# A change to a kernel

A Trainium2 kernel in raw Bass for eight cores. Each change is traced through the code before it is run; then its result is given, and at the end why.

## The inputs

From the reference program:

~~~python
D_MODEL = 1024
BATCH = 1
SEQ = 512
DEPTH = 1
N_MEM = 256
EPS = 1e-6
D_RNN = D_MODEL
LRU_BLOCKS = 8
LRU_BLOCK = D_RNN // LRU_BLOCKS
LRU_C = 8.0
CONV_W = 4
FOX_HEADS = 8
FOX_HEAD_DIM = D_MODEL // FOX_HEADS
D_FOX = FOX_HEADS * FOX_HEAD_DIM
Q_BLOCK = 128
MEM_HEADS = 4
MEM_HEAD_DIM = D_MODEL // MEM_HEADS
D_MEMATT = MEM_HEADS * MEM_HEAD_DIM
N_BRANCH = 3
D_FF = 4 * D_MODEL
OFF_LRU = 0
OFF_Q = OFF_LRU + D_RNN
OFF_K = OFF_Q + D_FOX
OFF_V = OFF_K + D_FOX
OFF_MQ = OFF_V + D_FOX
OFF_GATE = OFF_MQ + D_MEMATT
OFF_F = OFF_GATE + N_BRANCH * D_MODEL
N_IN = OFF_F + FOX_HEADS
kernel_name = 'hybrid_rglru_fox_memory_block'
_drawn_inputs = setup_inputs
def setup_inputs(seed: int = 0) -> dict:
    key = jax.random.key(seed)
    ks = jax.random.split(key, 26)
    f32 = jnp.float32
    def nrm(k, shape, fan_in):
        return jax.random.normal(k, shape, f32) * (fan_in ** -0.5)
    def gain(k):
        return 1.0 + 0.02 * jax.random.normal(k, (DEPTH, D_MODEL), f32)
    def small(k, shape):
        return 0.01 * jax.random.normal(k, shape, f32)
    a_c = jax.random.uniform(ks[8], (DEPTH, D_RNN), f32, minval=0.9, maxval=0.999)
    a0 = a_c ** (1.0 / LRU_C)
    lru_lambda = jnp.log(a0) - jnp.log1p(-a0)
    return {
        'x': jax.random.normal(ks[0], (BATCH, SEQ, D_MODEL), f32),
        'mem': jax.random.normal(ks[1], (BATCH, N_MEM, D_MODEL), f32),
        'g_mix_pre': gain(ks[2]),
        'w_in': nrm(ks[3], (DEPTH, D_MODEL, N_IN), D_MODEL),
        'conv_w': nrm(ks[4], (DEPTH, CONV_W, D_RNN), CONV_W),
        'conv_b': small(ks[5], (DEPTH, D_RNN)),
        'w_r': nrm(ks[6], (DEPTH, LRU_BLOCKS, LRU_BLOCK, LRU_BLOCK), LRU_BLOCK),
        'b_r': small(ks[7], (DEPTH, LRU_BLOCKS, LRU_BLOCK)),
        'w_i': nrm(ks[9], (DEPTH, LRU_BLOCKS, LRU_BLOCK, LRU_BLOCK), LRU_BLOCK),
        'b_i': small(ks[10], (DEPTH, LRU_BLOCKS, LRU_BLOCK)),
        'lru_lambda': lru_lambda,
        'b_f': jax.random.uniform(ks[11], (DEPTH, FOX_HEADS), f32, minval=1.0, maxval=6.0),
        'g_mem': gain(ks[12]),
        'w_mem_kv': nrm(ks[13], (DEPTH, D_MODEL, 2 * D_MEMATT), D_MODEL),
        'b_gate': small(ks[14], (DEPTH, N_BRANCH, D_MODEL)),
        'w_pa': nrm(ks[15], (DEPTH, D_RNN, D_MODEL), D_RNN),
        'w_pb': nrm(ks[16], (DEPTH, D_FOX, D_MODEL), D_FOX),
        'w_pc': nrm(ks[17], (DEPTH, D_MEMATT, D_MODEL), D_MEMATT),
        'w_o': nrm(ks[18], (DEPTH, D_MODEL, D_MODEL), D_MODEL),
        'g_mix_post': gain(ks[19]),
        'g_mlp_pre': gain(ks[20]),
        'w_up': nrm(ks[21], (DEPTH, D_MODEL, D_FF), D_MODEL),
        'w_down': nrm(ks[22], (DEPTH, D_FF, D_MODEL), D_FF),
        'g_mlp_post': gain(ks[23]),
    }
def setup_inputs(seed=0):
    import zlib
    import numpy as np
    out = dict(_drawn_inputs(seed))
    spreads = {}
    factors = {'g_mix_pre': 3.254,
     'b_r': 64.0,
     'b_i': 64.0,
     'g_mem': 8.0,
     'b_gate': 24.585,
     'g_mix_post': 10.343,
     'g_mlp_pre': 43.203,
     'g_mlp_post': 61.891,
     'conv_b': 8.0}
    for name, (base, spread) in spreads.items():
        noise = np.random.default_rng([zlib.crc32(name.encode()), seed]).standard_normal(out[name].shape)
        drawn = base * np.exp(spread * noise) if base else spread * noise
        out[name] = __import__('jax').numpy.asarray(drawn.astype(out[name].dtype))
    for name, factor in factors.items():
        out[name] = (out[name] * factor).astype(out[name].dtype)
    return out
~~~

## The kernel

This version passes the check below. Parts that the changes do not touch are left out, as marked.

~~~python
import itertools
from contextlib import ExitStack
import numpy as np
import concourse.bass as bass
import concourse.mybir as mybir
F32 = mybir.dt.float32
F32R = mybir.dt.float32r
ALU = mybir.AluOpType
ACT = mybir.ActivationFunctionType
AX = mybir.AxisListType
NCORES = 8
P = 128
T = 512
OWN = T // NCORES
NT = T // P
D = 1024
KD = D // P
HALF = D // 2
NM = 256
MT = NM // P
HEADS = 8
MEM_HEADS = 4
CONV_W = 4
EPS = 1e-6
LRU_C = 8.0
OFF_Q, OFF_K, OFF_V, OFF_MQ = D, 2 * D, 3 * D, 4 * D
OFF_GATE = 5 * D
OFF_F = 8 * D
FOX_SCALE = float(D // HEADS) ** -0.5
MEM_SCALE = float(D // MEM_HEADS) ** -0.5
MASKED = -1e30
LOG1P_TERMS = (1 / 15, 1 / 13, 1 / 11, 1 / 9, 1 / 7, 1 / 5, 1 / 3)
def four(name):
    return [(name, i) for i in range(4)]
UPS, DOWNS = ("up0", "up1", "up2", "up3"), ("dn0", "dn1", "dn2", "dn3")
BESIDE = four("q")[2:] + four("mq") + four("gc") + four("ga")
BESIDE_LRU = [BESIDE[b:b + 1] if b < 2 else BESIDE[2 * b - 2:2 * b] for b in range(KD)]
SLOTS = four("q")[:2]
for _b in range(KD):
    SLOTS += [("lru", _b)] + BESIDE_LRU[_b]
SLOTS += [("gb", 0), ("wmk", 0), ("gb", 1)] + four("wmk")[1:] + [("gb", 2)] + four("pa") + [("gb", 3)]
SLOTS += four("wmv") + four("wk") + four("pc") + four("wv") + four("pb") + four("wo")
SLOTS += four("up0") + four("up1") + four("up2") + four("dn0") + four("up3") + four("dn1") + four("dn2") + four("dn3")
NUMBER = {key: n for n, key in enumerate(SLOTS)}
LRU_SLOTS = [n for n, key in enumerate(SLOTS) if key[0] == "lru"]
STREAMED = [n for n, key in enumerate(SLOTS) if key[0] != "lru"]
STREAM_ROW = {n: j for j, n in enumerate(STREAMED)}
FREE_AT_FIRST = -1.0
LATE_BUFFERS = {8: NUMBER["pa", 3] + 0.5, 9: NUMBER["pa", 3] + 0.5, 10: NUMBER["pc", 1] + 0.5, 11: NUMBER["pc", 1] + 0.5,
                12: NUMBER["pc", 2] + 0.5, 13: NUMBER["pc", 3] + 0.5, 14: NUMBER["pc", 3] + 0.5, 15: NUMBER["pc", 3] + 0.5,
                16: NUMBER["wv", 3] + 0.5, 17: NUMBER["wv", 3] + 0.5}
def assign(numbers, free_at):
    buffer, since = {}, {}
    for n in numbers:
        buffer[n] = min(free_at, key=lambda b: (free_at[b], b))
        since[n] = free_at[buffer[n]]
        free_at[buffer[n]] = n
    return buffer, since
BUFFER, SINCE = assign(STREAMED, {b: LATE_BUFFERS.get(b, FREE_AT_FIRST) for b in range(18)})
LRU_RAWS = 3
LRU_BUFFER, LRU_SINCE = assign(LRU_SLOTS, {b: FREE_AT_FIRST for b in range(LRU_RAWS)})
SINCE.update(LRU_SINCE)
LOAD_ORDER = sorted((n for n in range(len(SLOTS)) if n not in LRU_SLOTS[LRU_RAWS:]), key=lambda n: (SINCE[n], n))
RAW_BUFS = 1 + max(BUFFER.values())
USES = {n: sum(BUFFER[m] == BUFFER[n] for m in BUFFER if m < n) + 1 for n in BUFFER}
GEMMS = ("q", "mq", "gc", "ga", "gb", "pa", "pc", "pb", "wo")
BANK = {g: n % 2 for n, g in enumerate(GEMMS)}
GATES, BRANCHES = ("gc", "ga", "gb"), ("pa", "pc", "pb")
NATS = ("q", "mq", "yc")
NAT_BANK = (2, 3, 7)
WMK_BANK = (4, 5, 6, 7)
WMV_BANK = 4
WK_BANK = (2, 3, 1)
S_BANK = (4, 5, 6, 7)
MG_BANK = (2, 3)
U2_BANK = (4, 5)
UP_BANK = (2, 3, 2, 3)
HID_BANK = (4, 5, 4, 5)
DN_BANK = 1
SUM_BANK, SQUARE_BANK = 6, 7
FILL_BANK = 1
FILL = {"post": 2, "first_sum": 9, "second_sum": 4, "turned": 4}
SCAN_BATCHES = ((0, 1), (2, 3), (4, 5), (6, 7))
LRU_RING = 4
STEPS = [("norm", 0), ("gain", 0), ("norm", 1), ("turn", 0), ("own", 0), ("norm", 2), ("turn", 1), ("high_low", 0), ("norm", 3)]
STEPS += [("turn", 2), ("high_low", 1), ("q", 0), ("turn", 3), ("high_low", 2), ("split", 0), ("high_low", 3), ("params", 0)]
STEPS += [("q", 1), ("split", 1)]
for _b in range(KD):
    STEPS += [("lru", _b)] + {2: [("nat_turn", "q")], 4: [("nat_turn", "mq")]}.get(_b, [])
    STEPS += [("split", _b + 2)] if _b + 2 < KD else []
# ... lines 91 to 96 left out
    STEPS += {1: [("nat", "q")], 2: [("mem_norms", 0)], 3: [("nat", "mq")], 5: [("gate", "gc")],
              7: [("gate", "ga")]}.get(_b, [])
STEPS += [("turn", 4), ("high_low", 4), ("lru_gates", KD - 1), ("gb", 0), ("wmk", 0), ("mem_q", 0), ("turn", 5), ("roots", 3), ("gb", 1)]
STEPS += [("wmk", 1), ("mem_q", 1), ("high_low", 5), ("wmk", 2), ("states", 3), ("wmk", 3), ("mem_q", 2), ("mem_q", 3), ("gb", 2)]
STEPS += [("mem_scores", 0)] + four("pa")[:3] + [("mem_hl", 0), ("mem_hl", 1), ("mem_turn", 0), ("pa", 3), ("branch", "pa")]
STEPS += [("mem_mix", i) for i in range(4)] + [("gb", 3), ("gate", "gb"), ("decay", 0)] + four("wmv") + [("wk", 0), ("nat", "yc")]
STEPS += [("wk", 1), ("nat_turn", "yc"), ("scores", 0), ("wk", 2), ("scores", 1), ("wk", 3), ("scores", 2), ("scores", 3)]
STEPS += four("pc")[:2] + [("u_hl", j) for j in range(NT)]
STEPS += [("prob_turn", b) for b in range(3)] + [("pc", 2), ("prob_turn", 3), ("pc", 3)]
STEPS += [("mix", 0), ("mix", 1), ("branch", "pc")] + [("mix", k) for k in range(2, KD)]
# ... lines 107 to 114 left out
GAIN_BANK = 6
TURN_BANK = (4, 2, 6, 4, 2, 2)
X_TILE = (3, 0, 1, 2)
CW, CB, BR, BI, LAM = 0, 4, 5, 6, 7
N_COLS = LAM + 1
N_PARAMS = N_COLS * KD + KD * HEADS + NT * HEADS + NT + NCORES
class Link:
    def __init__(self, eng, sem):
        self.eng, self.sem, self.n = eng, sem, 0
    def __call__(self, ins):
        self.n += 1
        ins.then_inc(self.sem, 1)
        self.eng.wait_ge(self.sem, self.n)
def build_program():
    nc = bass.Bass("TRN2", target_bir_lowering=False)
    dram = lambda name, shape: nc.dram_tensor(name, shape, F32, kind="ExternalInput").ap()
# ... lines 131 to 140 left out
    y_out = nc.dram_tensor("y", [P, HALF], F32, kind="ExternalOutput").ap()
    ctx = ExitStack()
    with ctx:
        KB = 1024
        base = -(-nc.sbuf_base // 32) * 32
        ctx.enter_context(nc.sbuf_tensor("arena", [P, 206 * 256], F32))
        def at(name, kib, shape, dt=F32):
            return nc.alloc_sbuf_tensor_at(name, [P] + shape, dt, offset=base + int(kib * KB))
        def sem(name):
            return ctx.enter_context(nc.semaphore(name))
        RAW, LRU_W, LRU_HI, UT, U, F, PR, XC, XCT, RR, GATE, OWNST, YA, YC, YB, QT, MQT, NAT, MERGED, CONST = (
            0, 64, 72, 80, 112, 128, 160, 168, 170, 174, 176, 182, 184, 186, 188, 190, 192, 194, 198, 200)
        SLOT_AT = [RAW + 8 * b for b in range(8)] + [LRU_W, LRU_HI, U, U + 8, PR, F, F + 8, UT + 24, F + 16, F + 24]
        raw = [at(f"raw{b}", kib, [2 * D]) for b, kib in enumerate(SLOT_AT)]
        LRU_AT = (LRU_W, LRU_W + 4, YC)
# ... lines 156 to 166 left out
        nat = [at(f"nat{n}", NAT + 2 * n, [HALF]) for n in range(2)]
        mem_in = at("mem_in", F + 24, [MT, D])
        memT = at("memT", LRU_W, [2, KD, NM], F32R)
        mem_hl = at("mem_hl", LRU_W, [2, MT, D], F32R)
# ... lines 171 to 180 left out
        RING_AT = [F + 6 * s for s in range(LRU_RING)]
        lru_t = [at(f"lru_t{s}", kib, [T]) for s, kib in enumerate(RING_AT)]
        lru_x = [at(f"lru_x{s}", kib + 2, [T]) for s, kib in enumerate(RING_AT)]
        lru_a = [at(f"lru_a{s}", kib + 4, [T]) for s, kib in enumerate(RING_AT)]
        tri = at("tri", PR, [T])
        head_of = at("head_of", XCT + 2, [T])
        head_of_r = at("head_of_r", XCT + 2, [T], F32R)
        valid_row = at("valid_row", RR, [T])
        c_hi = at("c_hi", XCT, [T], F32R)
        c_lo = at("c_lo", RR, [T], F32R)
        f_row = at("f_row", XCT, [T])
        fox_q = at("fox_q", F, [2, KD, T], F32R)
        fox_p = at("fox_p", PR, [4, T])
        fox_pT = at("fox_pT", F, [2, NT, T], F32R)
        fox_mixed = at("fox_mixed", F + 16, [KD, T])
        gate = at("gate", GATE, [3, HALF])
        ya = at("ya", YA, [KD, OWN])
        yb = at("yb", YB, [KD, OWN])
        yc = at("yc", YC, [KD, OWN])
# ... lines 200 to 207 left out
        branch = at("branch", UT + 4, [HALF])
# ... lines 209 to 213 left out
        pair = at("pair", CONST + 0.75, [P])
        causal = at("causal", CONST + 1.25, [OWN])
        params = at("params", CONST + 5.25, [N_PARAMS])
        ends = list(itertools.accumulate((0, N_COLS * KD, KD * HEADS, NT * HEADS, NT, NCORES)))
        cols, wf_raw, bf, valid_col, keep = (params[:, a:b] for a, b in itertools.pairwise(ends))
# ... lines 219 to 221 left out
        NSP = KD + NT * HEADS
        soft = at("soft", CONST + 2.75, [7, NSP])
        decay = at("decay", CONST + 4.1875, [NT, HEADS])
        slope = at("slope", CONST + 4.3125, [2, KD])
        stat = at("stat", CONST + 4.375, [4, 16])
        eps = stat[:, 0, 15:16]
        rows = at("rows", CONST + 4.625, [4, 8])
        ps = ctx.enter_context(nc.psum_tensor("ps", [P, 8, HALF], F32))
# ... lines 230 to 232 left out
        act_link, dve_link, pool_link = sem("act_link"), sem("dve_link"), sem("pool_link")
# ... lines 234 to 241 left out
        wf_hi, wf_lo, f_done, f_copied, f_turned, slope_ready, soft_in, soft_exp, decay_ready = (
            sem("wf_hi"), sem("wf_lo"), sem("f_done"), sem("f_copied"), sem("f_turned"), sem("slope_ready"), sem("soft_in"),
            sem("soft_exp"), sem("decay_ready"))
# ... lines 245 to 252 left out
        scan_t, scan_a, scan_xa, scan_root, scan_in, scanned, ya_ready = (
            sem("scan_t"), sem("scan_a"), sem("scan_xa"), sem("scan_root"), sem("scan_in"), sem("scanned"), sem("ya_ready"))
        gate_in, gate_ready, merged_ready = sem("gate_in"), sem("gate_ready"), sem("merged_ready")
        fox_consts, valid_landed, c_done, c_ready = (
            sem("fox_consts"), sem("valid_landed"), sem("c_done"), sem("c_ready"))
        fox_q_done, fox_q_hi, fox_q_lo = sem("fox_q_done"), sem("fox_q_hi"), sem("fox_q_lo")
        fs_done, fs_max, fs_exp, fs_p = sem("fs_done"), sem("fs_max"), sem("fs_exp"), sem("fs_p")
        u_hl_hi, u_hl_lo, u_hl_lo_pool = sem("u_hl_hi"), sem("u_hl_lo"), sem("u_hl_lo_pool")
# ... lines 261 to 270 left out
        def slot_landed(n):
            return landed[BUFFER[n]], 16 * USES[n]
        def lru_slot_landed(b):
            n = NUMBER["lru", b]
            return lru_landed[LRU_BUFFER[n]], 16 * (b // LRU_RAWS + 1)
        def used(name, i):
            return slot_used, NUMBER[name, i] + 1
        halves = [slice(h * HALF // 2, (h + 1) * HALF // 2) for h in range(2)]
        def heads_view(bank):
            return ps[:, bank].rearrange("p (k n) -> p k n", n=OWN)
        def turned_view(bank):
            return ps[:, bank].rearrange("p (j s n) -> p j s n", j=4, n=OWN)
        def turned_half(bank):
            return ps[:, bank, 0:2 * P].rearrange("p (j s n) -> p j s n", j=2, n=OWN)
        def chunks(t):
            return t.rearrange("p (s j) n -> p j s n", s=2)
        def mixed_view(v):
            return ps[:, 2 + v % 2].rearrange("p (k h n) -> p k h n", k=2, n=OWN)
        @block.sync
        def _(sp):
            def load(n):
# ... lines 292 to 308 left out
                elif b in (16, 17) and USES[n] == 1:
                    sp.wait_ge(*used("wv", 3))
                sp.dma_start(raw[b][:], stream[STREAM_ROW[n]]).then_inc(landed[b], 16)
            def window(n):
                sp.dma_start(u[:, X_TILE[n]], x_win[X_TILE[n]]).then_inc(rows_landed[n], 16)
# ... lines 314 to 324 left out
            sp.wait_ge(y_ready, 1)
            sp.dma_start(y_out, branch[:]).then_inc(stored, 16)
            sp.wait_ge(stored, 16)
        @block.gpsimd
        def _(pool):
            G = nc.gpsimd
# ... lines 331 to 333 left out
            link(G.memset(ident[:], 0.0))
            G.affine_select(out=ident[:], in_=ident[:], compare_op=ALU.not_equal, fill=1.0, base=0,
                            pattern=[[-1, P]], channel_multiplier=1).then_inc(consts_ready, 1)
            q = slice(0, OWN)
            link(G.memset(pair[:], 0.0))
            for h in range(2):
                half = pair[:, h * OWN:(h + 1) * OWN]
# ... lines 341 to 344 left out
            G.affine_select(out=causal[q], in_=causal[q], compare_op=ALU.is_ge, fill=MASKED, base=0,
                            pattern=[[-1, OWN]], channel_multiplier=1).then_inc(consts_ready, 1)
            def spread(dst, row, landed_sem):
                for h in range(2):
                    half = row[:, h * HALF:(h + 1) * HALF]
                    pool.dma_start(dst[h * OWN:(h + 1) * OWN], half.partition_broadcast(OWN)[:, 0]).then_inc(landed_sem, 16)
            for name, i in STEPS:
                if (name, i) == ("lru", 0):
                    pool.wait_ge(xc_begun, 1)
                    pool.dma_start(g_mem_all[:], gains["g_mem"].partition_broadcast(P)[:, 0]).then_inc(g_mem_landed, 16)
                    for g in GATES:
                        b = "abc".index(g[1])
                        spread(gate[:, GATES.index(g)], b_gate_in[b:b + 1], bias_landed)
                elif name == "roots":
                    for b in SCAN_BATCHES[i]:
                        s = b % LRU_RING
                        pool.wait_ge(scan_xa, b + 1)
                        pool.wait_ge(scan_root, b + 1)
                        G.tensor_tensor(lru_x[s][:], lru_x[s][:], lru_t[s][:], ALU.mult).then_inc(scan_in, 1)
                elif name == "mem_scores":
                    pool.wait_ge(ri_done, KD)
                    pool.wait_ge(lru_ix, KD)
                    pool.wait_ge(scan_t, KD)
                    pool.dma_start(valid_row[0:HEADS], valid_row_in).then_inc(valid_landed, 16)
                    link(G.memset(tri[:], 1.0))
                    G.affine_select(out=tri[:], in_=tri[:], compare_op=ALU.is_ge, fill=0.0, base=0, pattern=[[1, T]],
                                    channel_multiplier=-1).then_inc(fox_consts, 1)
                    link(G.memset(head_of[0:HEADS], 1.0))
                    link(G.affine_select(out=head_of[0:HEADS], in_=head_of[0:HEADS], compare_op=ALU.is_ge, fill=0.0,
                                         base=0, pattern=[[1, T]], channel_multiplier=-OWN))
                    G.affine_select(out=head_of[0:HEADS], in_=head_of[0:HEADS], compare_op=ALU.is_ge, fill=0.0,
                                    base=OWN - 1, pattern=[[-1, T]], channel_multiplier=OWN).then_inc(fox_consts, 1)
                elif name == "u_hl" and i == NT - 1:
                    pool.wait_ge(fs_done, 4)
                    link(G.tensor_copy(u_hl[:, 0, i], u[:, i]))
                    G.tensor_tensor(u_hl[:, 1, i], u[:, i], u_hl[:, 0, i].bitcast(F32), ALU.subtract).then_inc(u_hl_lo_pool, 1)
                elif (name, i) == ("gate", "gb"):
                    pool.wait_ge(*used("gb", 3))
                    pool.dma_start(x_own[:], x_own_in).then_inc(late_landed, 16)
                    for dst, row in ((g_post, "g_mix_post"), (g_pre2, "g_mlp_pre"), (g_post2, "g_mlp_post")):
                        spread(dst, gains[row], late_landed)
        @block.scalar
        def _(act):
            A = nc.scalar.activation
            link = Link(act, act_link)
            def split(b):
                act.wait_ge(*lru_slot_landed(b))
                if b >= 2:
                    act.wait_ge(*used("lru", b - 2))
                A(lru_hi[b % 2][:], lru_raw[b % LRU_RAWS][:], ACT.Copy).then_inc(lru_w_hi, 1)
            def norm(n):
                src = u[:, X_TILE[n]] if n < NT else mem_in[:, n - NT]
                act.wait_ge(rows_landed[n], 16)
                if n:
                    act.wait_ge(norm_sum, n)
                if n == NT:
                    act.wait_ge(nat_turned, 1)
                A(squares[:] if n < NT else ps[:, 2:4].rearrange("p b n -> p (b n)"), src, ACT.Square, accum_out=stat[:, 0, n:n + 1]).then_inc(norm_sum, 1)
                if n == 0:
                    act.wait_ge(eps_ready, 1)
                act.wait_ge(norm_sum, n + 1)
                A(stat[:, 2, n:n + 1], stat[:, 0, n:n + 1], ACT.Sqrt, scale=1.0 / D, bias=eps).then_inc(norm_std, 1)
            def high(n):
                bank = TURN_BANK[n]
                src = ps[:, bank:bank + 2].rearrange("p b (k n) -> p (b k) n", n=P)
                act.wait_ge(turned, n + 1)
                if n == 0:
                    act.wait_ge(own_ready, 1)
                elif n == NT:
                    act.wait_ge(*used("lru", KD - 1))
                dst = uT[:, 0, :, X_TILE[n] * P:(X_TILE[n] + 1) * P] if n < NT else memT[:, 0, :, (n - NT) * P:(n - NT + 1) * P]
                A(dst, src, ACT.Copy).then_inc(turned_hi, 1)
            def row_norm(n, src, ready, value):
                act.wait_ge(ready, value)
                A(ps[:, SQUARE_BANK], src, ACT.Square, accum_out=stat[:, 0, 8 + n:9 + n]).then_inc(r_sum, 1)
                act.wait_ge(r_total, n + 1)
                A(stat[:, 2, 8 + n:9 + n], ps[:, SUM_BANK, n:n + 1], ACT.Sqrt, scale=1.0 / D, bias=eps).then_inc(r_std, 1)
# ... lines 422 to 555 left out
        def _(dve):
            V = nc.vector
            link = Link(dve, dve_link)
            def low(hi_sem, value, dst, src, hi, lo_sem):
                dve.wait_ge(hi_sem, value)
                V.tensor_tensor(dst, src, hi.bitcast(F32), ALU.subtract).then_inc(lo_sem, 1)
            def norm(n):
                x = u[:, X_TILE[n]] if n < NT else mem_in[:, n - NT]
                gain, there, value = (g_mix_all, g_mix_ready, 1) if n < NT else (g_mem_all, g_mem_landed, 16)
                dve.wait_ge(norm_std, n + 1)
                link(V.reciprocal(stat[:, 3, n:n + 1], stat[:, 2, n:n + 1]))
                dve.wait_ge(there, value)
                V.scalar_tensor_tensor(out=x, in0=x, scalar=stat[:, 3, n:n + 1], in1=gain[:], op0=ALU.mult,
                                       op1=ALU.mult).then_inc(normed, 1)
            def turned_bank(n):
                return ps[:, TURN_BANK[n]:TURN_BANK[n] + 2].rearrange("p b (k n) -> p (b k) n", n=P)
            def high_low(n):
                src = turned_bank(n)
                dst, t = (uT, X_TILE[n]) if n < NT else (memT, n - NT)
                c = slice(t * P, (t + 1) * P)
                low(turned_hi, n + 1, dst[:, 1, :, c], src, dst[:, 0, :, c], turned_lo)
            def log1p(e, s, y, p):
                link(V.tensor_scalar_add(s, e, 2.0))
                link(V.reciprocal(y, s))
                link(V.tensor_tensor(s, e, y, ALU.mult))
                link(V.tensor_tensor(y, s, s, ALU.mult))
                link(V.tensor_scalar(p, y, LOG1P_TERMS[0], None, ALU.mult))
                for term in LOG1P_TERMS[1:]:
                    link(V.scalar_tensor_tensor(out=p, in0=p, scalar=term, in1=y, op0=ALU.add, op1=ALU.mult))
                link(V.scalar_tensor_tensor(out=p, in0=p, scalar=1.0, in1=s, op0=ALU.add, op1=ALU.mult))
                link(V.tensor_scalar(p, p, 2.0, None, ALU.mult))
            def row_rstd(n):
                dve.wait_ge(r_std, n + 1)
                link(V.reciprocal(stat[:, 3, 8 + n:9 + n], stat[:, 2, 8 + n:9 + n]))
                return stat[:, 3, 8 + n:9 + n]
            def gate_sum(g):
                dve.wait_ge(*used(g, 3))
                dve.wait_ge(bias_landed, 16 * 6)
                b = GATES.index(g)
                V.tensor_tensor(gate[:, b], gate[:, b], ps[:, BANK[g]], ALU.add).then_inc(gate_in, 1)
# ... lines 596 to 608 left out
            def post():
                dve.wait_ge(late_landed, 16 * 7)
                rstd = row_rstd(0)
                link(V.scalar_tensor_tensor(out=branch[:], in0=ps[:, BANK["wo"]], scalar=rstd, in1=g_post[:], op0=ALU.mult,
                                            op1=ALU.mult))
                V.tensor_tensor(h1[:], branch[:], x_own[:], ALU.add).then_inc(h1_ready, 1)
                rstd = row_rstd(1)
                for c in halves:
                    V.scalar_tensor_tensor(out=u2[:, c], in0=h1[:, c], scalar=rstd, in1=g_pre2[:, c],
                                           op0=ALU.mult, op1=ALU.mult).then_inc(u2_ready, 1)
            def relu_out(c):
                dve.wait_ge(slot_used, NUMBER[UPS[c], 3] + 1)
                if c >= 2:
                    dve.wait_ge(hid_turned, c - 1)
                V.tensor_scalar(relu[c % 2][:], ps[:, UP_BANK[c]], 0.0, None, ALU.max).then_inc(relued, 1)
            def norm_out():
                rstd = row_rstd(2)
                link(V.scalar_tensor_tensor(out=branch[:], in0=ps[:, DN_BANK], scalar=rstd, in1=g_post2[:], op0=ALU.mult,
                                            op1=ALU.mult))
                V.tensor_tensor(branch[:], branch[:], h1[:], ALU.add).then_inc(y_ready, 1)
            def convolve(b):
                dve.wait_ge(xc_begun, b + 1)
                for s in range(1, CONV_W):
                    ins = V.scalar_tensor_tensor(out=xc[b % 2][:, s:T], in0=ps[:, 4 + b % 2, 0:T - s],
                                                 scalar=cols[:, CW + CONV_W - 1 - s, b:b + 1], in1=xc[b % 2][:, s:T],
                                                 op0=ALU.mult, op1=ALU.add)
                    if s < CONV_W - 1:
                        link(ins)
                    else:
                        ins.then_inc(xc_ready, 1)
            def scan(b):
                s = b % LRU_RING
                starts = lru_a[s][:].rearrange("p (c n) -> p c n", n=OWN)[:, :, 0]
                link(V.tensor_tensor(starts, starts, keep[:], ALU.mult))
                dve.wait_ge(scan_in, b + 1)
                V.tensor_tensor_scan(lru_t[s][:], lru_a[s][:], lru_x[s][:], 0.0, ALU.mult, ALU.add).then_inc(scanned, 1)
            for name, i in STEPS:
# ... lines 646 to 660 left out
                elif (name, i) == ("nat", "yc"):
                    dve.wait_ge(*used("wmv", 3))
                    dve.wait_ge(nat_turned, 1)
                    V.tensor_copy(nat[0][:].rearrange("p (b n) -> p b n", b=2),
                                  ps[:, WMV_BANK:WMV_BANK + 2, 0:NM]).then_inc(nat_ready, 1)
                elif name == "yb":
                    dve.wait_ge(*used("wv", i))
                    V.tensor_copy(nat[0][:, i * P:(i + 1) * P], ps[:, S_BANK[i], 0:P]).then_inc(yb_nat, 1)
                elif name == "post":
                    post()
# ... lines 671 to 680 left out
                elif name == "soft":
# ... lines 682 to 688 left out
                    log1p(soft[:, 2], soft[:, 3], soft[:, 4], soft[:, 5])
                    link(V.tensor_scalar(soft[:, 6], soft[:, 0], -1.0, 0.0, ALU.mult, ALU.max))
                    link(V.tensor_tensor(soft[:, 6], soft[:, 6], soft[:, 5], ALU.add))
                    V.tensor_tensor(decay[:], soft[:, 6, KD:NSP].rearrange("p (t h) -> p t h", h=HEADS),
                                    valid_col[:].unsqueeze(2).broadcast_to([P, NT, HEADS]), ALU.mult).then_inc(decay_ready, 1)
                    V.tensor_scalar(slope[:, 0], soft[:, 6, 0:KD], LRU_C / 4, None, ALU.mult)
                    V.tensor_scalar(slope[:, 1], soft[:, 6, 0:KD], -LRU_C / 2, None, ALU.mult).then_inc(slope_ready, 1)
                elif name == "mem_q":
                    c = slice(i * OWN, (i + 1) * OWN)
# ... lines 698 to 702 left out
                elif name == "mem_scores":
                    dve.wait_ge(ms_done, 1)
                    link(V.reduce_max(rows[:, 0, 0:2], ps[:, 2].rearrange("p (b n) -> p b n", n=NM), axis=AX.X))
                    V.tensor_scalar(rows[:, 1, 0:2], rows[:, 0, 0:2], -1.0, None, ALU.mult).then_inc(ms_max, 1)
                    dve.wait_ge(ms_exp, 2)
                    link(V.reciprocal(rows[:, 0, 2:4], rows[:, 2, 0:2]))
                    for b in range(2):
                        V.tensor_scalar(mem_p[:, b], mem_p[:, b], rows[:, 0, 2 + b:3 + b], None, ALU.mult).then_inc(ms_p, 1)
                elif name == "mem_hl":
                    low(mem_hl_hi, i + 1, mem_hl[:, 1, i], mem_in[:, i], mem_hl[:, 0, i], mem_hl_lo)
# ... lines 713 to 732 left out
                elif name == "decay":
                    dve.wait_ge(valid_landed, 16)
                    h = slice(0, HEADS)
                    link(V.tensor_scalar(valid_row[h], valid_row[h], -MASKED, MASKED, ALU.mult, ALU.add))
                    dve.wait_ge(c_done, 1)
                    dve.wait_ge(fox_consts, 2)
                    V.tensor_copy(head_of_r[h], head_of[h])
                    link(V.tensor_tensor(valid_row[h], ps[h, 3], valid_row[h], ALU.add))
                    link(V.tensor_copy(c_hi[h], valid_row[h]))
                    V.tensor_tensor(c_lo[h], valid_row[h], c_hi[h].bitcast(F32), ALU.subtract).then_inc(c_ready, 1)
                elif name == "wk":
                    for h in (2 * i, 2 * i + 1):
                        c = slice(h * OWN, (h + 1) * OWN)
                        low(fox_q_hi, h + 1, fox_q[:, 1, :, c], heads_view(WK_BANK[h % 3]), fox_q[:, 0, :, c], fox_q_lo)
                elif name == "scores":
                    dve.wait_ge(fs_done, i + 1)
                    link(V.reduce_max(rows[:, 0, 4 + i:5 + i], ps[:, S_BANK[i]], axis=AX.X))
                    V.tensor_scalar(rows[:, 1, 4 + i:5 + i], rows[:, 0, 4 + i:5 + i], -1.0, None, ALU.mult).then_inc(fs_max, 1)
                    dve.wait_ge(fs_exp, i + 1)
                    link(V.reciprocal(rows[:, 3, 4 + i:5 + i], rows[:, 2, 4 + i:5 + i]))
                    V.tensor_scalar(fox_p[:, i], fox_p[:, i], rows[:, 3, 4 + i:5 + i], None, ALU.mult).then_inc(fs_p, 1)
                elif name == "u_hl" and i < NT - 1:
                    low(u_hl_hi, i + 1, u_hl[:, 1, i], u[:, i], u_hl[:, 0, i], u_hl_lo)
# ... lines 756 to 763 left out
        def _(pe):
            mm = nc.tensor.matmul
            def product(dst, lhs, rhs, start, stop):
                mm(dst, lhs(0), rhs(0), start=start, stop=False)
                mm(dst, lhs(0), rhs(1), start=False, stop=False)
                return mm(dst, lhs(1), rhs(0), start=False, stop=stop)
            def half_gemm(n, rows_k, bank, first, last):
                pe.wait_ge(*slot_landed(n))
                for kk in range(2):
                    for h in range(2):
                        c = kk * D + h * HALF
                        ins = mm(ps[h * OWN:(h + 1) * OWN, bank], rows_k[:, kk], raw[BUFFER[n]][:, c:c + HALF],
                                 start=first and kk == 0, stop=last and kk == 1)
                ins.then_inc(slot_used, 1)
            def by_halves(bank, k, w, rows_k, start, stop):
                for m in range(2):
                    ins = mm(ps[m * OWN:(m + 1) * OWN, bank, k * OWN:(k + 1) * OWN], w[:, m * OWN:(m + 1) * OWN], rows_k,
                             start=start, stop=stop)
                return ins
            def mem_q_part(w, k):
                return mem_q_lo_half[k // 4][:, k % 4] if w else mem_q_hi_all[:, k]
# ... lines 785 to 800 left out
            def fill(place):
                for _ in range(FILL[place]):
                    mm(ps[:, FILL_BANK, 0:P], ident[:], ident[:], start=True, stop=True)
            def turn_blocks(src, bank, blocks):
                for n, j in enumerate(blocks):
                    ins = nc.tensor.transpose(ps[:, bank, n * P:(n + 1) * P], src[:, j * P:(j + 1) * P], ident[:])
                return ins
            OF_ROWS = {"q": (own, own_ready, 1), "mq": (own, own_ready, 1), "gc": (own, own_ready, 1), "ga": (own, own_ready, 1),
                       "gb": (own, own_ready, 1), "pc": (yc, nat_used, 3), "pa": (ya, ya_ready, KD), "pb": (yb, yb_ready, 2),
                       "wo": (mg, mg_ready, 1)}
            BANK_READ = {"gc": (nat_ready, 1), "ga": (nat_ready, 2), "gb": (gate_in, 1), "pa": (gate_in, 2), "pc": (gate_in, 3),
                         "pb": (merged_ready, 1), "wo": (merged_ready, 2)}
            pe.wait_ge(consts_ready, 3)
            for name, i in STEPS:
# ... lines 815 to 967 left out
                        ins = mm(ps[:, 6 + g], wri_raw[:, i, g], xc[i % 2][:], start=True, stop=True)
                    ins.then_inc(ri_done, 1)
                elif name == "decay":
                    pe.wait_ge(fox_consts, 2)
                    pe.wait_ge(decay_ready, 1)
                    pe.wait_ge(mm_ready, 4)
                    for t in range(NT):
                        ins = mm(ps[0:HEADS, 3, t * P:T], decay[:, t], tri[:, 0:T - t * P], start=t == 0, stop=t == NT - 1)
                    ins.then_inc(c_done, 1)
                elif name == "wk":
                    pe.wait_ge(*slot_landed(number))
                    if i == 0:
                        pe.wait_ge(nat_used, 1)
                        pe.wait_ge(c_ready, 1)
                        pe.wait_ge(merged_ready, 1)
                    for h in (2 * i, 2 * i + 1):
                        if h >= 3:
                            pe.wait_ge(fox_q_lo, h - 2)
                        for k in range(KD):
                            c = (h % 2) * D + k * P
                            ins = by_halves(WK_BANK[h % 3], k, raw[BUFFER[number]][:, c:c + P], qT[:, h], True, True)
                        ins.then_inc(slot_used if h % 2 else fox_q_done, 1)
                elif name == "scores":
                    if i == 0:
                        pe.wait_ge(c_ready, 1)
                        pe.wait_ge(nat_ready, 3)
                        pe.wait_ge(nat_used, 3)
                    pe.wait_ge(fox_q_lo, 2 * i + 2)
                    dst = ps[:, S_BANK[i]]
                    for k in range(KD):
                        product(dst, lambda w: fox_q[:, w, k, i * P:(i + 1) * P], lambda w: uT[:, w, k], k == 0, False)
                    for part in (c_hi, c_lo):
                        mm(dst, head_of_r[0:HEADS, i * P:(i + 1) * P], part[0:HEADS], start=False, stop=False)
                    mm(dst[:, T - OWN:T], pair[0:OWN], causal[0:OWN], start=False, stop=True).then_inc(fs_done, 1)
                elif name == "prob_turn":
                    pe.wait_ge(fs_p, i + 1)
                    for j in range(NT):
                        ins = nc.tensor.transpose(ps[:, S_BANK[i], j * P:(j + 1) * P], fox_p[:, i, j * P:(j + 1) * P], ident[:])
                    ins.then_inc(ft_done, 1)
                elif name == "mix":
                    if i == 0:
                        pe.wait_ge(ft_lo, 4)
                    if i >= 4:
                        pe.wait_ge(mix_v if i % 2 else mix_a, (i - 4) // 2 + 1)
                    for j in range(NT):
                        if i == 0:
                            pe.wait_ge(*((u_hl_lo, j + 1) if j < NT - 1 else (u_hl_lo_pool, 1)))
                        ins = product(ps[:, 4 + i % 4], lambda w: u_hl[:, w, j, i * P:(i + 1) * P], lambda w: fox_pT[:, w, j],
                                      j == 0, j == NT - 1)
                    ins.then_inc(mix_done, 1)
                elif name == "row_sum":
                    pe.wait_ge(r_sum, i + 1)
                    if i:
                        pe.wait_ge(r_std, i)
                    mm(ps[:, SUM_BANK, i:i + 1], pair[:], stat[:, 0, 8 + i:9 + i], start=True, stop=True).then_inc(r_total, 1)
                    if i < 2:
                        fill(("first_sum", "second_sum")[i])
# ... lines 1025 to 1032 left out
def rows_of(w):
    return w.reshape(4, 2, P, D).transpose(0, 2, 1, 3).reshape(4, P, 2 * D)
def columns_of(w):
    return w.reshape(KD, P, 2, 4, P).transpose(3, 1, 2, 0, 4).reshape(4, P, 2 * D)
def kernel(**inputs):
# ... lines 1038 to 1054 left out
    same = {
        "mem": a["mem"][0].reshape(MT, P, D),
        "stream": np.stack([slots[name][i] for name, i in SLOTS if name != "lru"]),
        "lru_w": w_z(0).reshape(KD, P, KD, P).transpose(2, 1, 0, 3).reshape(KD, P, D),
        "w_ri": np.stack([a["w_r"][0], a["w_i"][0]]).transpose(2, 1, 0, 3).reshape(P, 2 * D),
        "b_gate": a["b_gate"][0],
        **{g: a[g] for g in ("g_mix_pre", "g_mem", "g_mix_post", "g_mlp_pre", "g_mlp_post")},
    }
    table += [w_in[:, OFF_F:].reshape(KD, P, HEADS).transpose(1, 0, 2).reshape(P, KD * HEADS), np.tile(a["b_f"], (P, NT))]
    same = {name: np.ascontiguousarray(v) for name, v in same.items()}
    in_maps = []
    for core in range(NCORES):
# ... lines 1067 to 1071 left out
        before = np.zeros(NCORES, np.float32)
        before[NCORES - core:] = 1
        in_maps.append({**same, "x_win": window.reshape(NT, P, D), "x_own": np.concatenate(np.split(x[end - OWN:end], 2, axis=1)),
                        "params": np.concatenate(table + [valid.reshape(NT, P).T, np.tile(before, (P, 1))], axis=1),
                        "valid_row": np.tile(valid, (HEADS, 1))})
# ... lines 1077 to 1080 left out
~~~

## The check

Each version is built for the chip and then run in the instruction-level simulator with its race detector on. The run must end, and the outputs must be finite and agree with the reference within bounds. A version can fail by a data race, a semaphore race, a deadlock, NaN or inf, wrong values, a read of memory that it has not written, or a refusal by the build. The simulator fills memory that was never written with NaN and refuses most reads of bytes that still belong to an earlier tile.

## Change 1, to the kernel above

~~~diff
--- before.py
+++ after.py
@@ -33,12 +33,12 @@
 def four(name):
     return [(name, i) for i in range(4)]
 UPS, DOWNS = ("up0", "up1", "up2", "up3"), ("dn0", "dn1", "dn2", "dn3")
-BESIDE = four("q")[2:] + four("mq") + four("gc") + four("ga")
-BESIDE_LRU = [BESIDE[b:b + 1] if b < 2 else BESIDE[2 * b - 2:2 * b] for b in range(KD)]
-SLOTS = four("q")[:2]
+BESIDE = four("q")[1:] + four("mq") + four("gc") + four("ga")
+BESIDE_LRU = [BESIDE[max(2 * b - 1, 0):2 * b + 1] for b in range(KD)]
+SLOTS = four("q")[:1]
 for _b in range(KD):
     SLOTS += [("lru", _b)] + BESIDE_LRU[_b]
-SLOTS += [("gb", 0), ("wmk", 0), ("gb", 1)] + four("wmk")[1:] + [("gb", 2)] + four("pa") + [("gb", 3)]
+SLOTS += [("gb", 0), ("wmk", 0), ("gb", 1), ("wmk", 1), ("gb", 2), ("wmk", 2), ("gb", 3), ("wmk", 3)] + four("pa")
 SLOTS += four("wmv") + four("wk") + four("pc") + four("wv") + four("pb") + four("wo")
 SLOTS += four("up0") + four("up1") + four("up2") + four("dn0") + four("up3") + four("dn1") + four("dn2") + four("dn3")
 NUMBER = {key: n for n, key in enumerate(SLOTS)}
@@ -46,7 +46,7 @@
 STREAMED = [n for n, key in enumerate(SLOTS) if key[0] != "lru"]
 STREAM_ROW = {n: j for j, n in enumerate(STREAMED)}
 FREE_AT_FIRST = -1.0
-LATE_BUFFERS = {8: NUMBER["pa", 3] + 0.5, 9: NUMBER["pa", 3] + 0.5, 10: NUMBER["pc", 1] + 0.5, 11: NUMBER["pc", 1] + 0.5,
+LATE_BUFFERS = {8: NUMBER["wmv", 1] + 0.5, 9: NUMBER["wmv", 1] + 0.5, 10: NUMBER["pc", 1] + 0.5, 11: NUMBER["pc", 1] + 0.5,
                 12: NUMBER["pc", 2] + 0.5, 13: NUMBER["pc", 3] + 0.5, 14: NUMBER["pc", 3] + 0.5, 15: NUMBER["pc", 3] + 0.5,
                 16: NUMBER["wv", 3] + 0.5, 17: NUMBER["wv", 3] + 0.5}
 def assign(numbers, free_at):
@@ -60,7 +60,7 @@
 LRU_RAWS = 3
 LRU_BUFFER, LRU_SINCE = assign(LRU_SLOTS, {b: FREE_AT_FIRST for b in range(LRU_RAWS)})
 SINCE.update(LRU_SINCE)
-LOAD_ORDER = sorted((n for n in range(len(SLOTS)) if n not in LRU_SLOTS[LRU_RAWS:]), key=lambda n: (SINCE[n], n))
+LOAD_ORDER = sorted((n for n in range(len(SLOTS)) if n not in LRU_SLOTS[LRU_RAWS:]), key=lambda n: (SINCE[n], SLOTS[n] != ("lru", 0), n))
 RAW_BUFS = 1 + max(BUFFER.values())
 USES = {n: sum(BUFFER[m] == BUFFER[n] for m in BUFFER if m < n) + 1 for n in BUFFER}
 GEMMS = ("q", "mq", "gc", "ga", "gb", "pa", "pc", "pb", "wo")
@@ -83,8 +83,7 @@
 SCAN_BATCHES = ((0, 1), (2, 3), (4, 5), (6, 7))
 LRU_RING = 4
 STEPS = [("norm", 0), ("gain", 0), ("norm", 1), ("turn", 0), ("own", 0), ("norm", 2), ("turn", 1), ("high_low", 0), ("norm", 3)]
-STEPS += [("turn", 2), ("high_low", 1), ("q", 0), ("turn", 3), ("high_low", 2), ("split", 0), ("high_low", 3), ("params", 0)]
-STEPS += [("q", 1), ("split", 1)]
+STEPS += [("turn", 2), ("high_low", 1), ("turn", 3), ("split", 0), ("q", 0), ("high_low", 2), ("high_low", 3), ("params", 0), ("split", 1)]
 for _b in range(KD):
     STEPS += [("lru", _b)] + {2: [("nat_turn", "q")], 4: [("nat_turn", "mq")]}.get(_b, [])
     STEPS += [("split", _b + 2)] if _b + 2 < KD else []
@@ -97,10 +96,11 @@
     STEPS += {1: [("nat", "q")], 2: [("mem_norms", 0)], 3: [("nat", "mq")], 5: [("gate", "gc")],
               7: [("gate", "ga")]}.get(_b, [])
 STEPS += [("turn", 4), ("high_low", 4), ("lru_gates", KD - 1), ("gb", 0), ("wmk", 0), ("mem_q", 0), ("turn", 5), ("roots", 3), ("gb", 1)]
-STEPS += [("wmk", 1), ("mem_q", 1), ("high_low", 5), ("wmk", 2), ("states", 3), ("wmk", 3), ("mem_q", 2), ("mem_q", 3), ("gb", 2)]
-STEPS += [("mem_scores", 0)] + four("pa")[:3] + [("mem_hl", 0), ("mem_hl", 1), ("mem_turn", 0), ("pa", 3), ("branch", "pa")]
-STEPS += [("mem_mix", i) for i in range(4)] + [("gb", 3), ("gate", "gb"), ("decay", 0)] + four("wmv") + [("wk", 0), ("nat", "yc")]
-STEPS += [("wk", 1), ("nat_turn", "yc"), ("scores", 0), ("wk", 2), ("scores", 1), ("wk", 3), ("scores", 2), ("scores", 3)]
+STEPS += [("wmk", 1), ("mem_q", 1), ("high_low", 5), ("gb", 2), ("wmk", 2), ("states", 3), ("gb", 3), ("wmk", 3), ("mem_q", 2), ("mem_q", 3)]
+STEPS += [("pa", 0), ("mem_scores", 0)] + four("pa")[1:3] + [("mem_hl", 0), ("mem_hl", 1), ("tri", 0), ("mem_turn", 0), ("pa", 3)]
+STEPS += [("branch", "pa"), ("gate", "gb"), ("mem_mix", 0), ("mem_mix", 1), ("wmv", 0), ("mem_mix", 2), ("wmv", 1), ("mem_mix", 3), ("wmv", 2)]
+STEPS += [("decay", 0), ("wmv", 3), ("wk", 0), ("nat", "yc"), ("nat_turn", "yc"), ("wk", 1), ("scores", 0), ("wk", 2), ("scores", 1)]
+STEPS += [("wk", 3), ("scores", 2), ("scores", 3)]
 STEPS += four("pc")[:2] + [("u_hl", j) for j in range(NT)]
 STEPS += [("prob_turn", b) for b in range(3)] + [("pc", 2), ("prob_turn", 3), ("pc", 3)]
 STEPS += [("mix", 0), ("mix", 1), ("branch", "pc")] + [("mix", k) for k in range(2, KD)]
@@ -183,11 +183,11 @@
         lru_x = [at(f"lru_x{s}", kib + 2, [T]) for s, kib in enumerate(RING_AT)]
         lru_a = [at(f"lru_a{s}", kib + 4, [T]) for s, kib in enumerate(RING_AT)]
         tri = at("tri", PR, [T])
+        tri_r = at("tri_r", PR, [T], F32R)
         head_of = at("head_of", XCT + 2, [T])
         head_of_r = at("head_of_r", XCT + 2, [T], F32R)
         valid_row = at("valid_row", RR, [T])
-        c_hi = at("c_hi", XCT, [T], F32R)
-        c_lo = at("c_lo", RR, [T], F32R)
+        c_rows = at("c_rows", XCT, [T], F32R)
         f_row = at("f_row", XCT, [T])
         fox_q = at("fox_q", F, [2, KD, T], F32R)
         fox_p = at("fox_p", PR, [4, T])
@@ -222,6 +222,7 @@
         NSP = KD + NT * HEADS
         soft = at("soft", CONST + 2.75, [7, NSP])
         decay = at("decay", CONST + 4.1875, [NT, HEADS])
+        decay_hl = at("decay_hl", CONST + 1.5, [2, NT, HEADS], F32R)
         slope = at("slope", CONST + 4.3125, [2, KD])
         stat = at("stat", CONST + 4.375, [4, 16])
         eps = stat[:, 0, 15:16]
@@ -253,8 +254,8 @@
         scan_t, scan_a, scan_xa, scan_root, scan_in, scanned, ya_ready = (
             sem("scan_t"), sem("scan_a"), sem("scan_xa"), sem("scan_root"), sem("scan_in"), sem("scanned"), sem("ya_ready"))
         gate_in, gate_ready, merged_ready = sem("gate_in"), sem("gate_ready"), sem("merged_ready")
-        fox_consts, valid_landed, c_done, c_ready = (
-            sem("fox_consts"), sem("valid_landed"), sem("c_done"), sem("c_ready"))
+        fox_consts, tri_ready, valid_landed, c_done, c_ready = (
+            sem("fox_consts"), sem("tri_ready"), sem("valid_landed"), sem("c_done"), sem("c_ready"))
         fox_q_done, fox_q_hi, fox_q_lo = sem("fox_q_done"), sem("fox_q_hi"), sem("fox_q_lo")
         fs_done, fs_max, fs_exp, fs_p = sem("fs_done"), sem("fs_max"), sem("fs_exp"), sem("fs_p")
         u_hl_hi, u_hl_lo, u_hl_lo_pool = sem("u_hl_hi"), sem("u_hl_lo"), sem("u_hl_lo_pool")
@@ -334,7 +335,7 @@
             link(G.memset(ident[:], 0.0))
             G.affine_select(out=ident[:], in_=ident[:], compare_op=ALU.not_equal, fill=1.0, base=0,
                             pattern=[[-1, P]], channel_multiplier=1).then_inc(consts_ready, 1)
-            q = slice(0, OWN)
+            q = slice(OWN, P)
             link(G.memset(pair[:], 0.0))
             for h in range(2):
                 half = pair[:, h * OWN:(h + 1) * OWN]
@@ -369,17 +370,25 @@
                     link(G.memset(tri[:], 1.0))
                     G.affine_select(out=tri[:], in_=tri[:], compare_op=ALU.is_ge, fill=0.0, base=0, pattern=[[1, T]],
                                     channel_multiplier=-1).then_inc(fox_consts, 1)
-                    link(G.memset(head_of[0:HEADS], 1.0))
-                    link(G.affine_select(out=head_of[0:HEADS], in_=head_of[0:HEADS], compare_op=ALU.is_ge, fill=0.0,
-                                         base=0, pattern=[[1, T]], channel_multiplier=-OWN))
-                    G.affine_select(out=head_of[0:HEADS], in_=head_of[0:HEADS], compare_op=ALU.is_ge, fill=0.0,
-                                    base=OWN - 1, pattern=[[-1, T]], channel_multiplier=OWN).then_inc(fox_consts, 1)
+                    pool.wait_ge(fox_consts, 1)
+                    for j in range(4):
+                        link(G.tensor_copy(head_of[OWN:P, j * P:(j + 1) * P], pair[OWN:P]))
+                    link(G.memset(head_of[0:OWN], 1.0))
+                    for rows_at in (slice(0, 32), slice(32, OWN)):
+                        link(G.affine_select(out=head_of[rows_at], in_=head_of[rows_at], compare_op=ALU.is_ge, fill=0.0,
+                                             base=0, pattern=[[1, T]], channel_multiplier=-OWN))
+                        ins = G.affine_select(out=head_of[rows_at], in_=head_of[rows_at], compare_op=ALU.is_ge, fill=0.0,
+                                              base=OWN - 1, pattern=[[-1, T]], channel_multiplier=OWN)
+                        if rows_at.start == 0:
+                            link(ins)
+                        else:
+                            ins.then_inc(fox_consts, 1)
                 elif name == "u_hl" and i == NT - 1:
                     pool.wait_ge(fs_done, 4)
                     link(G.tensor_copy(u_hl[:, 0, i], u[:, i]))
                     G.tensor_tensor(u_hl[:, 1, i], u[:, i], u_hl[:, 0, i].bitcast(F32), ALU.subtract).then_inc(u_hl_lo_pool, 1)
                 elif (name, i) == ("gate", "gb"):
-                    pool.wait_ge(*used("gb", 3))
+                    pool.wait_ge(*used("pa", 3))
                     pool.dma_start(x_own[:], x_own_in).then_inc(late_landed, 16)
                     for dst, row in ((g_post, "g_mix_post"), (g_pre2, "g_mlp_pre"), (g_post2, "g_mlp_post")):
                         spread(dst, gains[row], late_landed)
@@ -689,8 +698,10 @@
                     log1p(soft[:, 2], soft[:, 3], soft[:, 4], soft[:, 5])
                     link(V.tensor_scalar(soft[:, 6], soft[:, 0], -1.0, 0.0, ALU.mult, ALU.max))
                     link(V.tensor_tensor(soft[:, 6], soft[:, 6], soft[:, 5], ALU.add))
-                    V.tensor_tensor(decay[:], soft[:, 6, KD:NSP].rearrange("p (t h) -> p t h", h=HEADS),
-                                    valid_col[:].unsqueeze(2).broadcast_to([P, NT, HEADS]), ALU.mult).then_inc(decay_ready, 1)
+                    link(V.tensor_tensor(decay[:], soft[:, 6, KD:NSP].rearrange("p (t h) -> p t h", h=HEADS),
+                                         valid_col[:].unsqueeze(2).broadcast_to([P, NT, HEADS]), ALU.mult))
+                    link(V.tensor_copy(decay_hl[:, 0], decay[:]))
+                    V.tensor_tensor(decay_hl[:, 1], decay[:], decay_hl[:, 0].bitcast(F32), ALU.subtract).then_inc(decay_ready, 1)
                     V.tensor_scalar(slope[:, 0], soft[:, 6, 0:KD], LRU_C / 4, None, ALU.mult)
                     V.tensor_scalar(slope[:, 1], soft[:, 6, 0:KD], -LRU_C / 2, None, ALU.mult).then_inc(slope_ready, 1)
                 elif name == "mem_q":
@@ -736,10 +747,15 @@
                     link(V.tensor_scalar(valid_row[h], valid_row[h], -MASKED, MASKED, ALU.mult, ALU.add))
                     dve.wait_ge(c_done, 1)
                     dve.wait_ge(fox_consts, 2)
-                    V.tensor_copy(head_of_r[h], head_of[h])
+                    V.tensor_scalar(c_rows[:], head_of[:], 0.0, None, ALU.mult)
+                    link(V.tensor_copy(head_of_r[:], head_of[:]))
+                    V.tensor_copy(c_rows[OWN:P, T - OWN:T], causal[OWN:P])
                     link(V.tensor_tensor(valid_row[h], ps[h, 3], valid_row[h], ALU.add))
-                    link(V.tensor_copy(c_hi[h], valid_row[h]))
-                    V.tensor_tensor(c_lo[h], valid_row[h], c_hi[h].bitcast(F32), ALU.subtract).then_inc(c_ready, 1)
+                    link(V.tensor_copy(c_rows[h], valid_row[h]))
+                    V.tensor_tensor(c_rows[32:32 + HEADS], valid_row[h], c_rows[h].bitcast(F32), ALU.subtract).then_inc(c_ready, 1)
+                elif name == "tri":
+                    dve.wait_ge(fox_consts, 1)
+                    V.tensor_copy(tri_r[:], tri[:]).then_inc(tri_ready, 1)
                 elif name == "wk":
                     for h in (2 * i, 2 * i + 1):
                         c = slice(h * OWN, (h + 1) * OWN)
@@ -968,11 +984,13 @@
                         ins = mm(ps[:, 6 + g], wri_raw[:, i, g], xc[i % 2][:], start=True, stop=True)
                     ins.then_inc(ri_done, 1)
                 elif name == "decay":
-                    pe.wait_ge(fox_consts, 2)
+                    pe.wait_ge(tri_ready, 1)
                     pe.wait_ge(decay_ready, 1)
                     pe.wait_ge(mm_ready, 4)
                     for t in range(NT):
-                        ins = mm(ps[0:HEADS, 3, t * P:T], decay[:, t], tri[:, 0:T - t * P], start=t == 0, stop=t == NT - 1)
+                        for w in range(2):
+                            ins = mm(ps[0:HEADS, 3, t * P:T], decay_hl[:, w, t], tri_r[:, 0:T - t * P],
+                                     start=t == 0 and w == 0, stop=t == NT - 1 and w == 1)
                     ins.then_inc(c_done, 1)
                 elif name == "wk":
                     pe.wait_ge(*slot_landed(number))
@@ -991,14 +1009,13 @@
                     if i == 0:
                         pe.wait_ge(c_ready, 1)
                         pe.wait_ge(nat_ready, 3)
+                    elif i == 3:
                         pe.wait_ge(nat_used, 3)
                     pe.wait_ge(fox_q_lo, 2 * i + 2)
                     dst = ps[:, S_BANK[i]]
                     for k in range(KD):
                         product(dst, lambda w: fox_q[:, w, k, i * P:(i + 1) * P], lambda w: uT[:, w, k], k == 0, False)
-                    for part in (c_hi, c_lo):
-                        mm(dst, head_of_r[0:HEADS, i * P:(i + 1) * P], part[0:HEADS], start=False, stop=False)
-                    mm(dst[:, T - OWN:T], pair[0:OWN], causal[0:OWN], start=False, stop=True).then_inc(fs_done, 1)
+                    mm(dst, head_of_r[:, i * P:(i + 1) * P], c_rows[:], start=False, stop=True).then_inc(fs_done, 1)
                 elif name == "prob_turn":
                     pe.wait_ge(fs_p, i + 1)
                     for j in range(NT):
~~~

### Trace

1. Hunks in order.
 - SLOTS and BESIDE move q1 behind lru0 and interleave gb with wmk ahead of pa.
 - LATE_BUFFERS 8 and 9 now date from wmv1 + 0.5.
 - LOAD_ORDER puts lru0 first.
 - STEPS moves turn 3, split 0 and q0. Later it reorders gb, wmk, pa, mem_mix, wmv, decay and nat_turn yc, and adds ("tri", 0).
 - Memory: tri_r over tri, c_rows over XCT in place of c_hi and c_lo, and decay_hl at CONST+1.5. A semaphore tri_ready is added.
 - Pool: causal moves to partitions 64..127, head_of grows to 128 partitions, and the late DMAs wait for pa3.
 - DVE: decay is split into two parts, c_rows is built, and tri_r is written.
 - PE: decay uses two F32R products per t. Scores end with one K=128 product. nat_used 3 is awaited only at i == 3.

2. Do slots and steps agree? BESIDE has 3+12 = 15 entries. b=0 takes [0:1] = q1, b=1 takes [1:3] = q2,q3, b=2 takes [3:5] = mq0,mq1, and b=7 takes [13:15] = ga2,ga3. All 15 are consumed. nat q at b=1 still follows q3, and b>=2 is as before. The lines that append BESIDE_LRU to STEPS are left out. The tail of STEPS runs gb0, wmk0, gb1, wmk1, gb2, wmk2, gb3, wmk3, pa0..3, wmv0..3, wk0..3, pc, which equals SLOTS. `used` therefore counts correctly, and the host stream is stacked from the same SLOTS.

3. Early steps: can they cycle? turn 3 uses banks 4,5 after turn 0. high_low 0 stands before it on both ACT and DVE, and norm 3 does too. ACT split 0 now precedes high_low 2 and waits only for the lru0 load, which LOAD_ORDER places first among SINCE = -1. q0 needs own, made earlier. None of the moved steps waits on a later step of another engine. The body of turn is left out.

4. LATE_BUFFERS 8 and 9 cover LRU_W and LRU_HI, where mem_hl lies, read until mem_mix 3. On PE mem_mix 3 now follows wmv1 and precedes wmv2. Loads dated wmv1 + 0.5 sort behind those that wmv0 and wmv1 need, so an SP wait for the last mem_mix cannot starve wmv1. The actual wait in load is left out, and no forecast rests on it.

5. Is wmv0 before mem_mix 2 safe? WMV_BANK is 4,5 and mixed_view uses banks 2,3, so the banks are disjoint. wmv slot i is taken to be one memory head, so slot i needs only head i. The PE wait of wmv is left out: a wait for all four at wmv0 would hang, a per-head wait would not. It stays open.

6. The pool DMA wait changes from gb3 to pa3. Slot pa3 now follows gb3, so reads of own by gb and of ya by pa are both covered, as they were when gb3 was last. It no longer covers mem_mix, which stands after pa3. The addresses of x_own and the gains are left out, so an overlap with mem_mix operands cannot be shown.

7. decay_hl: 2*4*8*4 = 256 B, at CONST+1.5 to 1.75. causal is 256 B at 1.25 to 1.5, so they touch without overlap. soft starts at 2.75. The allocations of lines 219 to 221 are not shown. The writes are `link(...decay)`, `link(tensor_copy(decay_hl[:, 0]...))`, then the subtraction with decay_ready. Both halves are written as F32R before PE's `decay_ready, 1`.

8. tri_r: the pool affine_select raises fox_consts to 1. DVE `dve.wait_ge(fox_consts, 1)` then copies in place and raises tri_ready. PE waits for tri_ready instead of fox_consts. Does head_of still get a wait? PE reads head_of_r only after c_ready, and DVE waited for fox_consts 2 before that. The pool branch waits for ri_done, lru_ix and scan_t at 8, none produced behind the DVE tri step, so there is no cycle.

9. Decay product: t=0, w=0 starts over bank 3 columns 0..511 with M=8. t=0, w=1 adds. t=1 writes 128..511 with N=384, and t=3 writes 384..511 with N=128. Only one start occurs, so the has_written bits stay set. Bank 3 was last used by mem_mix, and `mm_ready, 4` covers it. The sum hi+lo against exact ones keeps precision.

10. head_of: rows 64..127 copy pair[64:128] four times, a one where column mod 64 equals row-64. Rows 0..31: row r keeps columns 64r..64r+63, and rows 8..31 become zero. Rows 32..63 repeat this, provided affine_select counts channels from the slice start; the Trainium skill does not say. The sliced out/in form is already used on half-width tiles. Starts 0, 32 and 64 lie on quadrant boundaries. Each step is linked, and the last raises fox_consts to 2. Every byte of [P, T] is written.

11. c_rows: is any row unwritten or stale? `head_of*0` fills all 128 rows with zero. The link on the next copy waits behind it in VectorE's strict FIFO. That copy overwrites head_of in place after an earlier instruction reads the same bytes; the Trainium skill's VectorE page says the next operation is held until the pipe empties, and its caution concerns reading fresh results, not this direction. Then causal goes into rows 64..127, columns 448..511, hi into rows 0..7 after a link, and lo into rows 32..39 after another link. The subtraction has both inputs in quadrant 0, so the two-quadrant hang clause does not apply. The old bytes under XCT, `mem_p` and `f_row`, are finished by `c_done`.

12. Is causal visible to DVE? Its pool write raised consts_ready. PE waits for consts_ready 3, later raises c_done, and DVE waits for c_done before the copy.

13. Score value: for tile i, column m belongs to head 2i+m//64. Row h gives hi, row 32+h gives lo, and row 64+(m mod 64) gives causal in the last 64 columns. That matches the three old products. Zeros times zeros or -1e30 stay finite. The product is F32R on both sides, K=128, N=512, with stop on the last.

14. nat_used 3 at i == 3 only: nat_turn yc writes NAT_BANK 7, and S_BANK[3] is 7. Scores 0 and 1 use banks 4,5, read by nat yc, and `nat_ready, 3` at i=0 covers them. Score 2 uses bank 6, which nat_turn does not touch. nat_turn before wk1 waits on DVE's nat yc, which follows only wk0's low parts and wmv3, both earlier on PE. No cycle.

15. Bank rotation: gb bank 0, pa bank 1 behind gate_in 2, pc bank 0 behind gate_in 3. gate_in stays in order gc, ga, gb. wk uses bank 1 behind merged_ready 1 from branch pa, and banks 2,3 behind c_ready.

16. Weighing: no printed line shows a fault. The riskiest new access is the K=128 read of c_rows and head_of_r, closed by `dve.wait_ge(fox_consts, 2)` and the c_ready chain. The remaining doubt is the unseen waits of wmv and load, and the late DMA addresses. The forecast is a pass.

Verdict before the run: it passes the check (chance of passing: 73 in 100).

### Result

The version passed the check. It also gave the right result on a Trainium2 chip.

## Why change 1 passed

A near version failed with a data race:

~~~text
RaceCondition: Serialization hazard (Pool instruction with Q7 core 4 reading SBUF partitions 64-79 then Pool instruction with Q7 core 0 reading SBUF partitions 64-79): the earlier instruction is Pool instruction #33 and engine Pool is only synchronized with Pool instructions through #32 when the current instruction issues; two Q7 cores both reading, or both writing, the same 16 SBUF partitions at the same time can corrupt data and hang the Pool engine (seen on trn2 hardware). Make the Pool engine wait for the earlier instruction's completion before it issues the current one.
Earlier instruction:
[cut]
~~~

From that version to this one:

~~~diff
--- before.py
+++ after.py
@@ -371,4 +371,5 @@
                     G.affine_select(out=tri[:], in_=tri[:], compare_op=ALU.is_ge, fill=0.0, base=0, pattern=[[1, T]],
                                     channel_multiplier=-1).then_inc(fox_consts, 1)
+                    pool.wait_ge(fox_consts, 1)
                     for j in range(4):
                         link(G.tensor_copy(head_of[OWN:P, j * P:(j + 1) * P], pair[OWN:P]))
~~~

The place most easily broken is the Pool sequence under `mem_scores`. The `affine_select` on `tri[:]` starts at partition 0, so its core 4 serves partitions 64-79. The new `G.tensor_copy(head_of[OWN:P, ...], pair[OWN:P])` starts at 64, so its core 0 reads the same partitions. Different tensors do not help: the message forbids two Q7 cores reading, or both writing, the same 16 partitions at once. The Trainium skill's GPSIMD page adds that consecutive Pool instructions are no barrier between cores.

`pool.wait_ge(fox_consts, 1)` keeps it right. The select carries `.then_inc(fox_consts, 1)`, so Pool issues the first copy only after it completes. The near version lacks exactly that line, and its message names core 4, then core 0, on 64-79. The cut message does not print the earlier instruction, but the `memset` before the `tri` select and the later copies are linked, and the added line waits for exactly the select's increment, so it is the `tri` select.

Later changes of start partition are also guarded. The copies, the memset and the first three `head_of` selects use `link`. The last select, at 32, raises `fox_consts` to 2; DVE waits for that before `c_ready`, PE needs `c_ready` for `fs_done`, and Pool's `u_hl` waits for `fs_done` 4. In the old kernel these selects all started at partition 0, so the core map did not shift here.

The trace in hindsight. No step examined the deciding pair. Step 8 names the increment and step 10 the links, but the Pool wait between `tri` and the copies is never quoted, so the pass was reached without closing the main risk.
False: step 5, "one memory head, so slot i needs only head i". `wmv` comes from `rows_of`, which hands out 256 rows per slot with all columns, so slot 0 touches all four heads. `mixed_view` holds two chunks for four heads, so `wmv` i likely takes the chunks of `mem_mix` i.
False: step 11, "held until the pipe empties". The page says an instruction that is not held starts earlier, and this copy starts in quadrant 0, as the instruction before it does.
Steps 2 to 6 leaned partly on left-out lines, and step 13 on the unseen filling of `pair`. The pass settles the `wmv` wait, the load waits and the late DMA addresses for this version.

To carry over. When a Pool compute instruction is added with a different start partition from its predecessor, recount which Q7 core serves each 16 partitions in both. If the cores differ, check that Pool waits for the first one's completion, even when the tensors are unrelated.
